# A change to a kernel

A Trainium2 kernel in raw Bass. Each change is traced through the code before it is run; then its result is given, and at the end why.

## The inputs

From the reference program:

~~~python
D_MODEL = 1024
BATCH = 1
SEQ = 512
DEPTH = 1
EPS = 1e-6
NEG_INF = -1e30
FORCE_SCORE = 1e4
N_BRANCH = 3
GMLP_WIDTH = 1024
GMLP_GROUPS = 4
GMLP_GROUP_DIM = GMLP_WIDTH // GMLP_GROUPS
GMLP_CHUNK = 128
NSA_HEADS = 16
NSA_KV_GROUPS = 4
NSA_HEAD_DIM = 64
NSA_HPG = NSA_HEADS // NSA_KV_GROUPS
NSA_Q_WIDTH = NSA_HEADS * NSA_HEAD_DIM
NSA_KV_WIDTH = NSA_KV_GROUPS * NSA_HEAD_DIM
CMP_BLOCK = 32
CMP_STRIDE = 16
CMP_HIDDEN = 256
SEL_BLOCK = 64
SEL_TOP_N = 16
WINDOW = 512
NSA_Q_CHUNK = 64
RNN_WIDTH = 1024
RNN_HEADS = 16
RNN_HEAD_DIM = RNN_WIDTH // RNN_HEADS
CONV_WIDTH = 4
LRU_C = 8.0
D_FF = -(-8 * D_MODEL // (3 * 256)) * 256
IN_SPLITS = (GMLP_WIDTH, GMLP_WIDTH, NSA_Q_WIDTH, 6 * NSA_KV_WIDTH, N_BRANCH * NSA_HEADS, RNN_WIDTH, RNN_WIDTH, N_BRANCH * D_MODEL)
D_IN = sum(IN_SPLITS)
DEPTH_2 = 2
HEAD_DIM = 64
N_HEADS_A = 8
N_HEADS_B = 8
N_KV_HEADS_B = 2
DILATED_BRANCHES = ((128, 1), (512, 4), (2048, 16))
WINDOW_B = 128
REL_BUCKETS = 32
RWKV_HEAD = 64
def setup_inputs(seed=0):
    out = dict(first_inputs(seed))
    for name, value in second_inputs(seed + 1).items():
        if name != "x":
            out[name + "_2"] = value
    return out
def setup_inputs(seed=0):
    import zlib
    import numpy as np
    out = dict(_drawn_inputs(seed))
    spreads = {}
    factors = {'gmlp_ln_b': 2.707,
     'nsa_pe_k': 8.0,
     'rnn_ba': 4.947,
     'rnn_bx': 3.595,
     'attn_sink_2': 8.0,
     'rk_gn_w_2': 2.744,
     'rk_gn_b_2': 6.57,
     'rk_w1_2': 6.127,
     'rk_w2_2': 5.954}
    for name, (base, spread) in spreads.items():
        noise = np.random.default_rng([zlib.crc32(name.encode()), seed]).standard_normal(out[name].shape)
        drawn = base * np.exp(spread * noise) if base else spread * noise
        out[name] = __import__('jax').numpy.asarray(drawn.astype(out[name].dtype))
    for name, factor in factors.items():
        out[name] = (out[name] * factor).astype(out[name].dtype)
    return out
~~~

## The kernel

This version passes the check below. Parts that the changes do not touch are left out, as marked.

~~~python
import math
import numpy as np
import concourse.bass as bass
from concourse import mybir
F32 = mybir.dt.float32
F32R = mybir.dt.float32r
BF16 = mybir.dt.bfloat16
ALU = mybir.AluOpType
ACT = mybir.ActivationFunctionType
AX = mybir.AxisListType
P = 128
S = 512
D = 1024
NB = D // P
QT = S // P
PIECE = 2048
UNIT = 1024
# ... lines 18 to 25 left out
NMLP = MLP // P
HMLP = NMLP // 2
# ... lines 28 to 37 left out
NSA_WIDE = 1280
# ... lines 39 to 53 left out
PIECES, PIECE0, SPLIT, SPLIT0 = [], {}, [], {}
# ... lines 55 to 57 left out
        SPLIT0[_name] = len(SPLIT)
# ... lines 59 to 72 left out
def before_in_ring(s):
    s -= 3
    while s >= 0 and not ringed(s):
        s -= 3
# ... lines 77 to 83 stand in the diff
        self.nc, self.sems, self.counts, self.values = nc, {}, {}, {}
        self.counting = True
# ... lines 86 to 91 left out
    def at(self, *event):
        if self.counting:
            return self.values.get(event)
        return self.values[event]
class Lane:
    def __init__(self, name, e, signals):
        self.name, self.e, self.signals, self.met, self.newest = name, e, signals, {}, None
    def wait_ge(self, mark):
        if mark is None or self.signals.counting:
            return
        sem, value = mark
        if self.met.get(sem.name, 0) < value:
            self.met[sem.name] = value
            self.e.wait_ge(sem, value)
    def up(self, name, *events, by=1):
        s = self.signals
        s.counts[name] = s.counts.get(name, 0) + by
        self.newest = (s.semaphore(name), s.counts[name])
        for event in events:
            s.values[event] = self.newest
        return self.newest[0], by
    def mark(self, *event):
        self.signals.values[event] = self.newest
# ... lines 115 to 122 left out
def memory(nc, I, out):
    g = Core()
    g.I, g.out, g.sig = I, out, Signals(nc)
    g.at = g.sig.at
    base = -(-nc.sbuf_base // 64) * 64
    g.psum = [nc.alloc_psum_tensor(f"bank{i}", [P, 512], F32) for i in range(4)]
    g.psum_pair = nc.alloc_psum_tensor("banks4_5", [P, 1024], F32)[:, :]
    g.psum += [g.psum_pair[:, 0:512], g.psum_pair[:, 512:1024]]
    g.psum += [nc.alloc_psum_tensor(f"bank{i}", [P, 512], F32) for i in range(6, 8)]
    g.bank_of, g.bank_last, g.turn, g.rotating = {}, {}, 0, ROT
    def area(name, at, n, dtype=F32):
        assert at + n <= (nc.sbuf_usable_end - base) // 4, (name, at, n)
        return nc.alloc_sbuf_tensor_at(name, [P, n], dtype, offset=base + 4 * at)[:, :]
# ... lines 136 to 143 left out
        t.name, t.weights, t.last, t.kt, t.nx, t.next = name, weights, weights[-1], kt, next_norm, next_weights
        t.out, t.gain, t.next_gain, t.parts, t.turned = out, gains[:, 0:D], gains[:, D:2 * D], parts, turned
        t.junk, t.stage = junk, stage
        return t
    class Shelf:
        def __init__(self, name, at, size):
            self.ap, self.top, self.size = area(name, at, size), 0, size
        def take(self, n):
            a = self.ap[:, self.top:self.top + n]
            self.top += n
            assert self.top <= self.size, (self.top, self.size)
            return a
        def take3(self, a, b):
            return three(self.take(a * b), b)
# ... lines 158 to 161 left out
    W0 = SLOT0 + 6 * UNIT
# ... lines 163 to 167 left out
    g.vec, at = {}, 0
    for name, n in VECS:
        g.vec[name] = g.vec_t[:, at:at + n]
        at += n
    g.ident, g.tri, g.bd, g.bdm = (k.take(P) for _ in range(4))
    g.eps = k.take(4)
    g.st = k.take3(QT, 8)
# ... lines 175 to 189 left out
    L.st = three(a.take(QT * 4), 4)
    L.uT = a.take3(NB, S)
    L.pre = Core()
    L.pre.nx, L.pre.out, L.pre.next_gain, L.pre.parts, L.pre.turned = "pre_mix", by_tokens(L.yB), L.yC[:, 0:2, :].rearrange(
        "p a b -> p (a b)"), L.hs, None
# ... lines 195 to 205 left out
    own = a.take(3 * NSA_WIDE)
# ... lines 207 to 279 left out
    for layer in range(2):
        M = Core()
        g.M.append(M)
        at = W0 + layer * 2 * NB * S
# ... lines 284 to 288 left out
    R = Core()
    g.R = R
    a = Shelf("rwkv", W0, 3 * NB * S + 4 * S)
    R.kv = a.take(2 * NB * S).rearrange("p (a b s) -> p a b s", a=2, s=S)
    R.rT = a.take3(NB, S)
    R.kT, R.vT = R.kv[:, 0], R.kv[:, 1]
    R.hT = R.vT
    R.lw, R.la = a.take(S), a.take(S)
    R.tg = a.take3(2, S)
# ... lines 298 to 307 stand in the diff
    R.LK = a.take(2048).rearrange("p (a u t) -> p a u t", a=2, t=CH)
    R.X = a.take3(2 * NCH, CH)
    lows = [area(f"scan_low{j}", SLOT0 + 3 * UNIT + (SPLIT0["w_ro"] + j) % 3 * UNIT, UNIT) for j in range(3)]
    R.Y, R.XT = three(lows[0], CH), [three(q, CH) for q in lows[1:]]
    a = Shelf("scan_head", W3 + 2 * NB * S, 2 * NB * S)
    R.eye, R.centre = a.take(CH), a.take(CH)
    R.rm = a.take(S)
    R.wd = [a.take3(2, P) for _ in range(2)]
    R.halves = a.take(48)
    R.w0h, R.a0h, R.ka2, R.omka = R.halves[:, 0:16], R.halves[:, 16:32], R.halves[:, 32:40], R.halves[:, 40:48]
    R.kkh = a.take(8)
    R.kk = a.take(S)
    R.sg, R.ta, R.kd = (a.take3(2, S) for _ in range(3))
    R.e1 = a.take(1056)
    ed = [R.e1[:, 522 * d:522 * d + 522] for d in range(2)]
    R.e0 = three(R.e1[:, 0:1044], 522)[:, :, 1:521].rearrange("p d (c t) -> p d c t", t=65)[:, :, :, 0:CH]
    R.e1s = [three(ed[0][:, 2:522], 65)[:, :, 0:CH], three(ed[1][:, 0:520], 65)[:, :, 0:CH]]
    R.wcs = [a.take3(2, NCH) for _ in range(3)]
    R.BB, R.KB = (a.take3(2, S) for _ in range(2))
    a = Shelf("scan_b", W3, 2 * NB * S)
    R.LM = [a.take3(2 * NCH, CH) for _ in range(2)]
    R.G1, R.TBK = [a.take3(2 * NCH, CH) for _ in range(2)], [a.take3(4 * NCH, CH) for _ in range(2)]
    R.TB, R.TK = [q[:, 0:2 * NCH] for q in R.TBK], [q[:, 2 * NCH:4 * NCH] for q in R.TBK]
    a = Shelf("scan_c", W3 + 4 * NB * S, END - W3 - 4 * NB * S)
    R.wg = [a.take3(2, P) for _ in range(2)]
    R.lm = a.take(2 * 6 * CH).rearrange("p (d l a) -> p d l a", d=2, l=6)
    R.mM = a.take(4 * CH).rearrange("p (d a t) -> p d a t", d=2, a=2)
    assert 48 <= a.top - 16 * CH and a.top <= 48 + 3 * S
    R.TV = [a.take3(NCH, CH) for _ in range(2)]
    R.U, R.SA, R.Sb, R.Sw = (a.take3(2, CH) for _ in range(4))
    R.oS, R.sq = a.take3(2, S), a.take(S)
    R.ys = pair("rwkv_y", W0, NB * S)
    heads_at = W3 + 2 * NB * S
    R.apart = {"ro_unit0": pair("ro_unit0", heads_at + 1208 + S, UNIT), "ro_unit2": pair("ro_unit2", W3 + 4 * UNIT, UNIT),
               "ro_unit3": pair("ro_unit3", W3, UNIT)}
    R.sqs = [R.sq, R.KB[:, 1, :]]
    late_rates = area("last_gate", W0 + 3 * NB * S, 2 * S)
    R.gates = {NB - 2: R.kd, NB - 1: three(late_rates, S)}
# ... lines 346 to 353 left out
    R.t = outcome("rwkv_out", ("w_ro",), NB, "mlp1", "w_m110", rwkv_out, rwkv_gains, g.M[1].hs, stage="rwkv_out")
# ... lines 355 to 359 left out
def bank(g, pe, key, i=None):
    if i is None:
        i = g.turn % g.rotating
        g.turn += 1
    if i in g.bank_last:
        pe.wait_ge(g.at("drained", g.bank_last[i]))
    g.bank_last[i] = key
    g.bank_of[key] = i
    return g.psum[i]
# ... lines 369 to 371 left out
def fence(g, lane, phase):
    for other in ("pe", "act", "dve", "pool"):
        lane.wait_ge(g.at("end", phase, other))
# ... lines 375 to 393 left out
def act_unit(g, act, s):
    piece, raw = raw_unit(g, s)
    act.wait_ge(g.at("landed", piece))
    if s in ENTRY:
        for event in entry_free(s):
            act.wait_ge(g.at(*event))
    elif before_in_ring(s) >= 0:
        act.wait_ge(g.at("unit_read", before_in_ring(s)))
    act.e.activation(halves(g, s)[0], raw, ACT.Copy).then_inc(*act.up("act_unit_high", ("high", s)))
def low_unit(g, lane, s):
    piece, raw = raw_unit(g, s)
    hi, lo = halves(g, s)
    lane.wait_ge(g.at("high", s))
    lane.e.tensor_tensor(lo, raw, hi.bitcast(F32), ALU.subtract).then_inc(*lane.up(f"{lane.name}_unit_low", ("low", s)))
# ... lines 408 to 435 left out
        ps = bank(g, pe, key)
# ... lines 437 to 458 left out
def pe_token_gemm(g, pe, name, sets, part, ready):
    for n in range(sets):
        banks = [bank(g, pe, (name, (n, qt))) for qt in range(QT)]
        for k in range(NB):
# ... lines 463 to 477 left out
            if k % 2 == 1:
                pe.mark("unit_read", s)
# ... lines 480 to 485 stand in the diff
        if f % 2 and s < GROUP_END[GROUP_OF[name]]:
# ... lines 487 to 537 left out
def pe_half_block(g, pe, t, nb, half):
    key, s, at = (t.next, nb), SPLIT0[t.next] + nb, 2 * P * half
    ps = g.psum[g.bank_of[key]] if half else bank(g, pe, key)
    pe.wait_ge(g.at("high", s))
    pe.wait_ge(g.at("low", s))
    for k in range(NB):
        hi, lo = (w[:, k * P:(k + 1) * P] for w in halves(g, s))
        xh, xl = (x[:, at:at + 2 * P] for x in cols(t.parts, k))
        for q in (2 * half, 2 * half + 1):
            pe.wait_ge(g.at("part_high", (t.nx, q, k // 4)))
            pe.wait_ge(g.at("part_low", (t.nx, q, k // 4)))
# ... lines 549 to 564 left out
def pe_out_gemm(g, pe, name, kt, part, ready, t=None):
    for n in range(2):
        banks = [bank(g, pe, (name, (n, q))) for q in range(QT)]
        late = LATE if t and n else 0
        for k, q in [(k, q) for k in range(kt - late) for q in range(QT)] + [(k, q) for q in range(QT) for k in range(kt - late, kt)]:
# ... lines 570 to 587 left out
            if f % 2 and q == QT - 1:
                pe.mark("unit_read", s)
    if t and t.nx:
        for q in (2, 3):
            pe_turn(g, pe, t, q)
def pe_turn(g, pe, t, q):
    for c in range(2):
# ... lines 595 to 601 stand in the diff
        act.wait_ge(g.at("gathered", t.name, n, q))
        if q >= 2 or n:
# ... lines 604 to 607 left out
    act.e.activation(dst, src, ACT.Square, accum_out=g.st[:, q, n:n + 1]).then_inc(*act.up("act_norm", ("squared", t.name, n, q)))
def act_out_root(g, act, t, q):
    act.wait_ge(g.at("squared", t.name, 1, q))
    act.wait_ge(g.at("first_mean", t.name, q))
    act.e.activation(g.st[:, q, 3:4], g.st[:, q, 1:2], ACT.Sqrt, scale=1.0 / D, bias=g.st[:, q, 2:3]).then_inc(
        *act.up("act_norm", ("root", t.name, q)))
def act_pre_root(g, act, t, q):
    act.e.activation(t.out[:, q, :], g.x[:, q, :], ACT.Square, accum_out=g.st[:, q, 5:6]).then_inc(*act.up("act_norm"))
    act.wait_ge(act.newest)
    act.e.activation(g.st[:, q, 6:7], g.st[:, q, 5:6], ACT.Sqrt, scale=1.0 / D, bias=g.eps[:, 0:1]).then_inc(
        *act.up("act_norm", ("root", t.nx, q)))
def turned_block(g, lane, t, q, c):
    return filled(g, lane, ("turned", t.nx, q, c))[:, :].rearrange("p (j t) -> p j t", t=P)
def turned_part(t, part, q, c):
# ... lines 622 to 635 stand in the diff
def turned_events(nx, k):
    return [(part, (nx, q, k // 4)) for q in range(QT) for part in ("part_high", "part_low")]
def act_seam(g, act, t, steps):
    for what, i in steps:
        if what == "unit":
            act_unit(g, act, i)
        else:
            act_out_square(g, act, t, *i)
    act.e.activation(g.st[:, 0, 3:4], g.eps[:, 0:1], ACT.Sqrt).then_inc(*act.up("act_norm"))
    act.wait_ge(act.newest)
    for q in range(QT):
# ... lines 647 to 650 left out
        act.wait_ge(g.at("stream_new", t.name, q))
# ... lines 652 to 655 left out
def act_out(g, act, t):
    for what, i in out_steps(t.last, t.kt, True):
        if what == "unit":
            act_unit(g, act, i)
        else:
            act_out_square(g, act, t, *i)
    units = list(first_units(t.next)) if t.next else []
    for q in range(QT):
        act_out_square(g, act, t, 1, q)
        act_out_root(g, act, t, q)
        if not t.nx:
# ... lines 667 to 679 stand in the diff
    dve.wait_ge(g.at("first_part", t.name, n, q))
    dve.e.tensor_tensor(out, out, ps[:, :], ALU.add).then_inc(
# ... lines 682 to 689 left out
def dve_first_mean(g, dve, t, q):
    dve.wait_ge(g.at("squared", t.name, 0, q))
    dve.e.tensor_scalar(g.st[:, q, 2:3], g.st[:, q, 0:1], 1.0 / D, EPS, ALU.mult, ALU.add).then_inc(
        *dve.up("dve_norm", ("first_mean", t.name, q)))
def dve_stream(g, dve, t, q):
    dve.wait_ge(g.at("root", t.name, q))
    dve.e.reciprocal(g.st[:, q, 4:5], g.st[:, q, 3:4]).then_inc(*dve.up("dve_norm"))
# ... lines 697 to 700 left out
    dve.e.scalar_tensor_tensor(x, t.out[:, q, :], g.st[:, q, 4:5], x, ALU.mult, ALU.add).then_inc(
        *dve.up("dve_stream", ("stream_new", t.name, q)))
def dve_normed(g, dve, t, q):
# ... lines 704 to 709 stand in the diff
    for what, i in steps:
        if what == "unit":
            low_unit(g, dve, i)
# ... lines 713 to 729 left out
def dve_out(g, dve, t):
# ... lines 731 to 739 left out
    units = list(first_units(t.next)) if t.next else []
    for q in range(QT):
        if t.junk:
            dve_out_sum(g, dve, t, 1, q)
        if t.nx and q:
# ... lines 745 to 762 stand in the diff
    pool.wait_ge(g.at("gains", t.name))
# ... lines 764 to 767 left out
def first_part_copies(g, lane, t):
    for what, i in out_steps(t.weights[0], t.kt, False):
        if what == "unit":
            act_unit(g, lane, i) if lane.name == "act" else low_unit(g, lane, i)
        elif turns(i[1]) == lane.name:
            key = (t.weights[0], i)
            drain_copy(g, lane, key, t.out[:, i[1], half_of(i[0])], filled(g, lane, key)[:, :], ("first_part", t.name, *i))
# ... lines 775 to 782 left out
def drain_copy(g, lane, key, dst, src, *events, last=True):
    events = events + ((("drained", key),) if last else ())
    if lane.name == "act":
        return lane.e.activation(dst, src, ACT.Copy).then_inc(*lane.up("act_drained", *events))
    return lane.e.tensor_copy(dst, src).then_inc(*lane.up("dve_drained", *events))
# ... lines 788 to 791 left out
def pe_front(g, pe):
# ... lines 793 to 800 left out
    for fb in range(NB):
        ps = bank(g, pe, ("mixed", fb))
# ... lines 803 to 806 left out
        m.then_inc(*pe.up("pe_mixed", ("filled", ("mixed", fb))))
    end(g, pe, "front")
def act_front(g, act):
# ... lines 810 to 812 left out
    units = first_units("w_v")
# ... lines 814 to 828 left out
        half, qt = i
# ... lines 830 to 832 left out
    for what, i in gemm_steps("w_u", NB, range(NB)):
# ... lines 834 to 838 left out
        if i < QT:
            act.wait_ge(g.at("centred", i))
            act.wait_ge(act.newest)
            act.e.activation(L.sqs, L.V[:, i, :], ACT.Square, accum_out=L.st[:, i, 1:2]).then_inc(*act.up("act_ln"))
        if i == QT - 1:
            act.wait_ge(act.newest)
            act.e.activation(L.st[:, :, 2], L.st[:, :, 1], ACT.Sqrt, scale=1.0 / D, bias=g.eps[:, 0:1]).then_inc(
                *act.up("act_ln", ("deviations",)))
    end(g, act, "front")
def dve_front(g, dve):
    L, st = g.L1, g.L1.st
    dve.wait_ge(g.at("first_gain"))
    units = first_units("w_v")
# ... lines 852 to 866 left out
        for qt in range(QT):
# ... lines 868 to 870 left out
    dve.e.tensor_tensor(st[:, :, 0], sums[:, 0], sums[:, 1], ALU.add).then_inc(*dve.up("dve_ln"))
    dve.wait_ge(dve.newest)
    dve.e.tensor_scalar(st[:, :, 0], st[:, :, 0], 1.0 / D, None, ALU.mult).then_inc(*dve.up("dve_ln"))
    dve.wait_ge(dve.newest)
    for qt in range(QT):
        dve.e.tensor_scalar(L.V[:, qt, :], L.V[:, qt, :], st[:, qt, 0:1], None, ALU.subtract).then_inc(
            *dve.up("dve_ln", ("centred", qt)))
    for what, i in gemm_steps("w_u", NB, range(NB)):
# ... lines 879 to 881 left out
        if i == QT - 1:
            dve.wait_ge(g.at("deviations"))
            dve.e.reciprocal(st[:, :, 3], st[:, :, 2]).then_inc(*dve.up("dve_ln"))
            dve.wait_ge(dve.newest)
        if i >= QT:
            qt = i - QT
            dve.e.scalar_tensor_tensor(L.V[:, qt, :], L.V[:, qt, :], st[:, qt, 3:4], L.lng, ALU.mult, ALU.mult).then_inc(
# ... lines 889 to 891 left out
    for fb in range(NB):
        dve.wait_ge(g.at("u", fb))
        ps = filled(g, dve, ("mixed", fb))
        dve.e.tensor_tensor(L.yA[:, fb, :].rearrange("p (n t) -> p n t", t=P), ps[:, :].rearrange("p (n t) -> p n t", t=P),
                            L.bsB[:, fb // 2, :].unsqueeze(1).broadcast_to((P, QT, P)), ALU.add).then_inc(
            *dve.up("dve_drained", ("drained", ("mixed", fb))))
# ... lines 898 to 900 left out
def pool_front(g, pool):
    L, I = g.L1, g.I
    pool.e.memset(g.eps[:, 0:1], EPS).then_inc(*pool.up("pool_set"))
    pool.e.memset(g.eps[:, 1:2], GN_EPS).then_inc(*pool.up("pool_set", ("eps",)))
    pool.e.dma_start(L.pre.next_gain, I["gains"][0, :].partition_broadcast(P)).then_inc(*pool.up("first_gain_landed", ("first_gain",), by=16))
    pool.e.dma_start(g.ident, I["ident"][:, :]).then_inc(*pool.up("ident_landed", ("ident",), by=16))
    pool.wait_ge(g.at("landed", 0))
    for dst, src in ((g.vec_t, I["vecs"][:, :]), (g.tri, I["tri"][:, :]), (g.bd, I["bd"][:, :])):
        pool.e.dma_start(dst, src).then_inc(*pool.up("consts_landed", ("consts",), by=16))
    for dst, src in ((L.lng, I["ln_g"][0, :].partition_broadcast(P)), (L.lnb, I["ln_b"][0, :].partition_broadcast(P)),
                     (L.wsT, I["wsT"].rearrange("p (a b) -> p a b", b=P)),
                     (L.bsB, I["bs"][0, :].partition_broadcast(P).rearrange("p (a b) -> p a b", b=P))):
        pool.e.dma_start(dst, src).then_inc(*pool.up("ln_landed", ("ln_consts",), by=16))
# ... lines 914 to 921 left out
    ps = bank(g, pe, "gates")
# ... lines 923 to 932 left out
    ps = bank(g, pe, "gates_t")
    pe.wait_ge(g.at("drained", "gates"))
    for qt in range(QT):
# ... lines 936 to 951 left out
def act_nsa_in(g, act):
# ... lines 953 to 964 left out
    for what, i in gemm_steps("w_kv", NB, range(8)):
        if what == "unit":
            act_unit(g, act, i)
        elif turns(i) == "act":
            for n, (dst, src) in enumerate(kv_parts(L, i, filled(g, act, ("w_kv", i)))):
                drain_copy(g, act, ("w_kv", i), dst, src, last=n == 3)
    ps = filled(g, act, "gates_t")
# ... lines 972 to 974 left out
def dve_nsa_in(g, dve):
# ... lines 976 to 984 left out
    for what, i in gemm_steps("w_kv", NB, range(8)):
        if what == "unit":
            low_unit(g, dve, i)
        elif turns(i) == "dve":
            for n, (dst, src) in enumerate(kv_parts(L, i, filled(g, dve, ("w_kv", i)))):
                drain_copy(g, dve, ("w_kv", i), dst, src, last=n == 3)
            if i == 6:
                drain_copy(g, dve, "gates", L.gT[0:48, :], filled(g, dve, "gates")[0:48, :])
    end(g, dve, "nsa_in")
def pool_nsa_in(g, pool):
    L, I = g.L1, g.I
    fence(g, pool, "front")
    pool.e.dma_start(L.gw, I["w_gate"][:, :]).then_inc(*pool.up("gate_w_landed", ("gate_w_loaded",), by=16))
    pool.e.dma_start(L.w2, I["w_cmp2"].rearrange("p (a b c) -> p a b c", a=2, b=2)).then_inc(
        *pool.up("w2_landed", ("w2_loaded",), by=16))
    pool.e.dma_start(L.cneg, I["cneg"].rearrange("p (a b) -> p a b", b=NCMP)).then_inc(*pool.up("cneg_landed", by=16))
    pool.e.dma_start(L.rv, I["rowvalid"][:, :]).then_inc(*pool.up("cneg_landed", ("cneg_loaded",), by=16))
# ... lines 1002 to 1029 left out
    ps = bank(g, pe, "kc")
# ... lines 1031 to 1041 left out
    ps = bank(g, pe, "vc")
# ... lines 1043 to 1049 left out
    for qt in range(QT):
        ps = bank(g, pe, ("cmp", qt))
# ... lines 1052 to 1061 left out
        ps = filled(g, act, ("hid", c))
# ... lines 1063 to 1071 left out
    for qt in range(QT):
        act.wait_ge(g.at("cmp_shifted", qt))
        act.e.activation(L.Pc[:, qt], L.Pc[:, qt], ACT.Exp).then_inc(*act.up("act_cmp_exp", ("cmp_exp", qt)))
    for qt in (1, 3):
# ... lines 1076 to 1082 left out
    ps = filled(g, dve, "kc")
# ... lines 1084 to 1091 left out
    for qt in range(QT):
        ps = filled(g, dve, ("cmp", qt))
# ... lines 1094 to 1097 left out
    for qt in range(QT):
# ... lines 1099 to 1108 left out
    for qt in range(QT):
        dve_compress_weights(g, dve, qt)
    for qt in (0, 2):
# ... lines 1112 to 1134 left out
    at = 0
# ... lines 1136 to 1173 left out
    for qt, at in score_blocks(i):
        for ps in banks:
            end_of = at + (qt + 1) * P
            pe.e.matmul(ps[:, end_of - P:end_of], L.identb, L.maskb, start=at == 0, stop=False, skip_group_check=True)
    for qt, at in score_blocks(i):
# ... lines 1179 to 1186 left out
        for par, ps in enumerate(banks):
# ... lines 1188 to 1193 left out
        ps = bank(g, pe, ("pt", n, i, par))
        for kt, at in weight_blocks(i):
# ... lines 1196 to 1205 left out
    for kt, at in weight_blocks(i):
# ... lines 1207 to 1215 left out
        ps = bank(g, pe, ("cpt", hh, par))
        for qt in range(QT):
# ... lines 1218 to 1229 left out
    for qt in range(QT):
# ... lines 1231 to 1253 left out
        ps = filled(g, act, ("score", n, i, par))
        act.wait_ge(g.at("maximum", n, par, SCORE_SETS[i][-1]))
        for qt, at in score_blocks(i):
# ... lines 1257 to 1294 left out
        ps = filled(g, dve, ("score", n, i, par))
        if n >= 3:
            dve.wait_ge(g.at("weights_read", n - 3))
        for qt, at in score_blocks(i):
# ... lines 1299 to 1312 left out
    for qt in range(2):
# ... lines 1314 to 1344 left out
        for qt in (3, 2):
# ... lines 1346 to 1355 left out
        ps = bank(g, pe, ("ri", nb, j))
# ... lines 1357 to 1374 left out
        at = j * NB + nb
# ... lines 1376 to 1506 left out
def pool_rglru(g, pool):
    L, I = g.L1, g.I
# ... lines 1509 to 1571 left out
    ps = filled(g, dve, key)
# ... lines 1573 to 1690 left out
    ps = bank(g, pe, "vb")
    pe.wait_ge(g.at("drained", ("w_a2", 13)))
    for qt in range(QT):
# ... lines 1694 to 1750 left out
    for qt in range(QT - 1):
        dve_attn_weighted(g, dve, 0, qt)
    for qt in (0, 2):
# ... lines 1754 to 1763 left out
        at = half_of(half)
        ps = filled(g, dve, ("bv", half))
        dve.e.tensor_tensor(A.bv[0:16, at], ps[0:16, :], A.mask[0:16, at], ALU.add).then_inc(
            *dve.up("dve_drained", ("drained", ("bv", half)), ("bv",)))
def pool_attn_in(g, pool):
    A, I = g.A, g.I
# ... lines 1770 to 1792 left out
def pe_attn_scores(g, pe, n, i):
# ... lines 1794 to 1798 left out
    for qt, at in attn_blocks(n, i):
        a0, a1 = keys(n, qt)
        for par, ps in enumerate(banks):
# ... lines 1802 to 1807 left out
        ps = bank(g, pe, ("apt", n, i, par))
        for kt, at in attn_blocks(n, i):
# ... lines 1810 to 1814 left out
def pe_attn_values(g, pe, n, i, o):
# ... lines 1816 to 1818 left out
    for kt, at in attn_blocks(n, i):
        _, a0, a1 = queries(n, kt)
# ... lines 1821 to 1826 left out
    for qt in range(QT):
# ... lines 1828 to 1844 left out
def act_attn_exps(g, act, n, i):
    A = g.A
    m = A.nm[:, n % 3]
    for qt, _ in attn_blocks(n, i):
        a0, a1 = keys(n, qt)
# ... lines 1850 to 1858 left out
def apt_copy(g, lane, n, i, par):
# ... lines 1860 to 1866 left out
    drain_copy(g, lane, key, attn_slot(g, n, i, par)[:, 0:w], filled(g, lane, key)[:, 0:w], key)
def attn_part(g, lane, n):
    return ("w_ao", n), filled(g, lane, ("ao", n))[:, :], cols(g.A.os, n)
def dve_attn_low(g, dve, n):
    low_part(g, dve, *attn_part(g, dve, n))
    dve.mark("drained", ("ao", n))
# ... lines 1873 to 1890 left out
def dve_attn_scores(g, dve, n, i):
    A = g.A
    for par in range(2):
        for qt, at in attn_blocks(n, i):
            a0, a1 = keys(n, qt)
# ... lines 1896 to 1953 left out
def pool_attn_bias(g, pool, n):
    sc = g.I["scratch"]
    for par in range(2):
# ... lines 1957 to 1959 left out
        pool.e.dma_start(g.A.BT[2 * (n % 3) + par], src).then_inc(*pool.up(f"bias_landed{n % 3}{par}", ("bias", n, par), by=16))
# ... lines 1961 to 1999 left out
def act_mlp(g, act, layer):
    M, nm = g.M[layer], f"mlp{layer}"
    fence(g, act, MLP_AFTER[layer])
    for j in range(2):
        name = f"w_m1{layer}{j}"
        for what, i in gemm_steps(name, NB, range(HMLP)):
# ... lines 2006 to 2008 left out
            if i >= 2 or j:
                act.wait_ge(g.at("relu_read", layer, *((j, i - 2) if i >= 2 else (j - 1, HMLP - 2 + i))))
            act.e.activation(M.relu[i % 2], filled(g, act, (name, i))[:, :], ACT.Relu).then_inc(
                *act.up("act_relu", ("relu", layer, j, i), ("drained", (name, i))))
            act.wait_ge(g.at("squared", layer, j, i))
            if j:
                act.wait_ge(g.at("hids_read", layer, 0))
            high_part(g, act, ("hid", layer, j, i), M.square[i % 2], cols(M.hids, i))
        if j == 0:
# ... lines 2018 to 2026 stand in the diff
            if what == "unit":
                low_unit(g, dve, i)
                continue
            q, x = M.relu[i % 2], M.square[i % 2]
            dve.wait_ge(g.at("relu", layer, j, i))
            if i >= 2 or j:
                for event in split_events(("hid", layer) + ((j, i - 2) if i >= 2 else (j - 1, HMLP - 2 + i))):
                    dve.wait_ge(g.at(*event))
            dve.e.tensor_tensor(x, q, q, ALU.mult).then_inc(*dve.up("dve_squared", ("squared", layer, j, i), ("relu_read", layer, j, i)))
            low_part(g, dve, ("hid", layer, j, i), x, cols(M.hids, i))
# ... lines 2037 to 2040 left out
def pool_mlp(g, pool, layer):
    M = g.M[layer]
    fence(g, pool, MLP_AFTER[layer])
# ... lines 2044 to 2049 stand in the diff
NARROW = {1: ("w_rw", 1), 4: ("w_ra", 1), 5: ("w_rg1", 2)}
BESIDE = {0: (1, 2), 2: (4, 3), 3: (5, None)}
# ... lines 2052 to 2054 left out
    for _ in range(done[nb] - (done[nb - 1] if nb else 0)):
        next(first, None)
# ... lines 2057 to 2062 stand in the diff
    for k in range(NB):
        for nb, ps in zip(blocks, banks):
# ... lines 2065 to 2075 left out
            elif nb == blocks[-1]:
                m.then_inc(*pe.up("pe_part"))
# ... lines 2078 to 2083 stand in the diff
            pe_side_gemm(g, pe, name, range(2), part, ready)
        pe_gemm(g, pe, name, NB, range(2 if c == 0 else 0, NB), lambda nb, k: part(k), lambda nb, k: ready(k),
                after=(lambda nb: early(pe, first, nb)) if c == 3 else None)
        small = BESIDE[c][0]
        pe_side_gemm(g, pe, NARROW[small][0], range(NARROW[small][1]), lambda k: mix_parts(g, small, k),
                     lambda k: split_events(("mix", small, k)), after=lambda k: pe.mark("mix_read", small, k))
    end(g, pe, "rwkv_in")
# ... lines 2091 to 2097 stand in the diff
        if before[0] is not None:
            act.wait_ge(g.at("part_low", ("mix",) + before))
    elif c == 1:
        act.wait_ge(g.at("x_kept"))
    else:
        act.wait_ge(g.at("part_low", ("mix", {4: 1, 5: 4}[c], k)))
    act.e.activation(mix_sum(g, c, k), R.hT[:, k, :], ACT.Copy, scale=R.own[:, m:m + 1]).then_inc(*act.up("act_mix", ("mix_own", c, k)))
def act_mix_high(g, act, c, k):
    act.wait_ge(g.at("mix_sum", c, k))
    if c == 3:
        act.wait_ge(g.at("filled", ("w_rr", NB - 1)))
    if c in NARROW:
        before = (c, k - 3) if k >= 3 else ({4: 1, 5: 4}.get(c), (6, 7, 5)[k])
# ... lines 2111 to 2113 left out
def dve_mix_sum(g, dve, c, k):
    R, m = g.R, 8 * c + k
    mp, mn, hT, q = g.vec["mu_prev"], g.vec["mu_next"], R.hT, mix_sum(g, c, k)
    for qt in range(QT):
        dve.wait_ge(g.at("stream", qt, k // 4))
    dve.wait_ge(g.at("mix_own", c, k))
    dve.e.scalar_tensor_tensor(q[:, 1:S], hT[:, k, 0:S - 1], mp[:, m:m + 1], q[:, 1:S], ALU.mult, ALU.add).then_inc(*dve.up("dve_mix"))
    dve.wait_ge(dve.newest)
    dve.e.scalar_tensor_tensor(q[:, 0:S - 1], hT[:, k, 1:S], mn[:, m:m + 1], q[:, 0:S - 1], ALU.mult, ALU.add).then_inc(
# ... lines 2123 to 2128 stand in the diff
            act_mix_own(g, act, other, k)
# ... lines 2130 to 2132 left out
def act_wide_block(g, act, c, nb):
    name = WIDE[c][0]
    if c == 3:
        act.wait_ge(g.at("mix_sum", BESIDE[c][0], nb))
    drain_copy(g, act, (name, nb), {0: g.R.rT, 2: g.R.kT, 3: g.R.vT}[c][:, nb, :], filled(g, act, (name, nb))[:, :])
    if wide_unit(name, nb) is not None:
# ... lines 2139 to 2150 stand in the diff
        for i in range(NB):
            if i + 1 < NB:
# ... lines 2153 to 2157 left out
            if wide is not None:
# ... lines 2159 to 2167 left out
        for what, i in gemm_steps(name, NB, range(n)):
            if what == "unit":
                act_unit(g, act, i)
                continue
            ps = filled(g, act, (name, i))
            dst, f = {1: (R.lw, ACT.Tanh), 4: (R.la, ACT.Copy), 5: (R.tg[:, i, :], ACT.Sigmoid)}[small]
            act.e.activation(dst, ps[:, :], f).then_inc(*act.up("act_drained", ("drained", (name, i))))
# ... lines 2175 to 2189 stand in the diff
            if i < NB:
                dve_mix_sum(g, dve, small, i)
            if wide is not None and i < NB:
                dve_mix_sum(g, dve, wide, i)
            if i == NB:
                if wide is not None:
# ... lines 2196 to 2209 left out
        for what, i in gemm_steps(name, NB, range(n)):
            if what == "unit":
                low_unit(g, dve, i)
    for _ in range(4):
        next(first)
# ... lines 2215 to 2222 stand in the diff
    pool.e.memset(R.e1, 1.0).then_inc(*pool.up("pool_set", ("e1_set",)))
    for k in range(NB - 3, NB):
        for event in split_events(("mix", 3, k)):
            pool.wait_ge(g.at(*event))
    for dst, src in ((R.lm, I["levels"].rearrange("p (d l a) -> p d l a", d=2, l=6)),
                     (R.mM, I["maskM"].rearrange("p (d a t) -> p d a t", d=2, a=2))):
        pool.e.dma_start(dst, src).then_inc(*pool.up("scan_landed", ("scan_consts",), by=16))
# ... lines 2230 to 2239 left out
def pe_heads(pe, out, left, right, start=True, stop=True, cross=0):
    for h in range(2):
        rows, to = slice(64 * h, 64 * h + 64), slice(64 * (h ^ cross), 64 * (h ^ cross) + 64)
# ... lines 2243 to 2248 left out
def pe_quarter(pe, out, left, right, frm, to, start=True, stop=True):
# ... lines 2250 to 2290 left out
def pe_head(g, pe, b):
    R = g.R
# ... lines 2293 to 2295 left out
    ps = bank(g, pe, ("kk2", b))
# ... lines 2297 to 2300 left out
    for d in range(2):
        own, other = slice(64 * d, 64 * d + 64), slice(64 - 64 * d, 128 - 64 * d)
        ps = bank(g, pe, ("decay_in", b, d))
        pe.e.matmul(ps[:, :], R.wd[b % 2][own, 0, :], lw[own], start=True, stop=True, skip_group_check=True).then_inc(
            *pe.up("pe_head", ("filled", ("decay_in", b, d))))
        ps = bank(g, pe, ("rate_in", b, d))
# ... lines 2307 to 2311 left out
def act_head(g, act, b):
    R = g.R
# ... lines 2314 to 2321 left out
    act.e.activation(R.kk, R.kT[:, b, :], ACT.Square, scale=g.vec["k_k"][:, b:b + 1]).then_inc(*act.up("act_head", ("kk_square", b)))
# ... lines 2323 to 2327 left out
    act.e.activation(R.kk, R.kk, ACT.Exp, scale=-0.5).then_inc(*act.up("act_head", ("kk_inverse", b)))
    yield
    for d in range(2):
        at = slice(8 * d + b, 8 * d + b + 1)
# ... lines 2332 to 2343 left out
    act.e.activation(R.kd, R.ta, ACT.Identity, scale=R.ka2[:, b:b + 1], bias=R.omka[:, b:b + 1]).then_inc(*act.up("act_head", ("kd_factor", b)))
# ... lines 2345 to 2355 left out
    for d in range(2):
        last = R.e1s[d][:, :, 0:1] if d else R.e1s[d][:, :, CH - 1:CH]
        act.e.activation(R.wcs[b % 3][:, d, :].unsqueeze(2), last, ACT.Copy).then_inc(*act.up("act_head", ("wc", b)))
    yield
    act.e.activation(R.sg, R.sg, ACT.Exp, scale=DECAY).then_inc(*act.up("act_head", ("e2", b)))
    yield
def dve_head(g, dve, b):
# ... lines 2363 to 2407 left out
    dve.e.scalar_tensor_tensor(R.kd, both(rT), g.vec["r_k"][:, b:b + 1], R.kd, ALU.mult, ALU.mult).then_inc(*dve.up("dve_head", ("bonus_in", b)))
# ... lines 2409 to 2449 left out
def act_rows(g, act, b):
# ... lines 2451 to 2453 left out
    for d in range(2):
        for e in range(2):
            key = ("tbk", b, d, e)
            drain_copy(g, act, key, (R.TB, R.TK)[e][o][:, 8 * d:8 * d + 8, :], packed(filled(g, act, key)[:, :]), key)
# ... lines 2458 to 2896 left out
def ro_free(unit):
    b = NB - 1
    turned = ("filled", ("xt", b, 5, 1))
# ... lines 2900 to 3060 left out
def pe_program(g, pe):
    pe.wait_ge(g.at("ident"))
# ... lines 3063 to 3129 left out
def sp_scan(g, sp):
    R = g.R
    src = g.I["rk2"].rearrange("p (a n) -> p a n", a=4)
    def load(b, name, dst, a):
        sp.e.dma_start(dst[b % 2], src[:, a:a + 2, b * P:(b + 1) * P]).then_inc(*sp.up(f"{name}_landed{b % 2}", (name, b), by=16))
# ... lines 3135 to 3151 left out
def sp_program(g, sp):
    for q in range(QT):
        sp.e.dma_start(g.x[:, q, :], g.I["x"][q * P:(q + 1) * P, :]).then_inc(*sp.up(f"x_first_landed{q}", ("x_loaded", q), by=16))
    units = {}
# ... lines 3156 to 3160 left out
    for i in order:
# ... lines 3162 to 3175 left out
        sp.e.dma_start(g.slots[i % RING][:, 0:n], g.I[name][:, a:a + n]).then_inc(*sp.up(f"weights_landed{i % RING}", ("landed", i), by=16))
    for q in range(QT):
        sp.wait_ge(g.at("stream_new", "mlp1_out", q))
        sp.e.dma_start(g.out[q * P:(q + 1) * P, :], g.x[:, q, :]).then_inc(*sp.up("out_stored", ("out",), by=16))
# ... lines 3180 to 3234 left out
def _layout(x):
# ... lines 3236 to 3274 left out
    for n, s in (("w_rr", "rk_w_r_2"), ("w_rk", "rk_w_k_2"), ("w_rv", "rk_w_v_2")):
# ... lines 3276 to 3281 left out
    o["bs"] = a["gmlp_bs"].reshape(1, -1)
    o["rnn_wa"], o["rnn_wx"] = a["rnn_wa"][0], a["rnn_wx"][0]
# ... lines 3284 to 3290 stand in the diff
    import concourse.bacc as bacc
    from concourse.bass_utils import run_bass_kernel_spmd
    nc = bacc.Bacc("TRN2", target_bir_lowering=False, num_devices=1)
    arrays = _layout(inputs)
    I = {n: nc.dram_tensor(f"in_{n}", a.shape, mybir.dt.from_np(a.dtype), kind="ExternalInput").ap()
         for n, a in arrays.items()}
    I["kept_x"] = nc.dram_tensor("kept_x", (S, D), F32, kind="Internal").ap()
    I["scratch"] = nc.dram_tensor("scratch", (16, 1024), F32, kind="Internal").ap()
# ... lines 3299 to 3302 left out
~~~

## The check

Each version is built for the chip and then run in the instruction-level simulator with its race detector on. The run must end, and the outputs must be finite and agree with the reference within bounds. A version can fail by a data race, a semaphore race, a deadlock, NaN or inf, wrong values, a read of memory that it has not written, or a refusal by the build. The simulator fills memory that was never written with NaN and refuses most reads of bytes that still belong to an earlier tile.

## Change 1, to the kernel above

~~~diff
--- before.py
+++ after.py
@@ -77,7 +77,7 @@
     return s
 VECS = [("conv_w", 32), ("conv_b", 8), ("rnn_ba", 8), ("rnn_bx", 8), ("rnn_lam", 8), ("pe_k", 16), ("pe_v", 16),
         ("mu_prev", 48), ("mu_next", 48), ("k_k", 8), ("k_a", 8), ("r_k", 8), ("gn_w", 8), ("gn_b", 8),
-        ("w0", 16), ("a0", 16)]
+        ("w0", 16), ("a0", 16), ("rk_gain", 8)]
 NVEC = sum(n for _, n in VECS)
 class Signals:
     def __init__(self, nc):
@@ -298,10 +298,13 @@
     W3 = W0 + a.size
     R.mixes = [pair(f"mix{j}", W3 + 2 * j * NB * S, NB * S) for j in range(2)]
     a = Shelf("rwkv_in", W3 + 4 * NB * S, 48 + 3 * S)
-    R.own = a.take(48)
+    a.take(48)
     R.raw = [a.take(S) for _ in range(3)]
     R.small = pair("mix_small", W3 + 4 * NB * S + a.size, 3 * S)
     R.kept = three(x_area, S)
+    a = Shelf("rwkv_own", W3 + 4 * NB * S + 48 + 3 * S + 2 * 3 * S, 48 + QT * P)
+    R.own, R.scaled = a.take(48), a.take3(QT, P)
+    R.diag = area("rwkv_diag", W0, 3 * len(ON_PE) * P).rearrange("p (k a f) -> p k a f", a=3, f=P)
     R.AR = [g.slots[(PIECE0["w_ro"] + (j + 1) % 3) % RING].rearrange("p (d c a t) -> p d c a t", d=2, a=2, t=CH) for j in range(3)]
     R.BR = [x_area[:, 2048 * j:2048 * (j + 1)].rearrange("p (a u t) -> p a u t", a=2, t=CH) for j in range(2)]
     a = Shelf("scan_a", SLOT0, 3 * UNIT)
@@ -480,6 +483,9 @@
 GAINS = {"pre_mix": 0, "merge": 1, "pre_ffn": 2, "ffn": 3, "attn": 4, "attn_out": 5, "mlp0": 6, "mlp0_out": 7, "rwkv": 8, "rwkv_out": 9,
          "mlp1": 10, "mlp1_out": 11}
 LATE = 6
+ON_PE = (5, 6, 7)
+def by_pe(c, k):
+    return c == 0 and k in ON_PE
 def out_steps(name, kt, last):
     for f in range(2 * kt):
         s = SPLIT0[name] + f // 2 + 3
@@ -595,7 +601,11 @@
         ps = bank(g, pe, ("turned", t.nx, q, c))
         pe.wait_ge(g.at("normed", t.nx, q))
         for j in range(4):
-            m = pe.e.transpose(ps[:, j * P:(j + 1) * P], t.out[:, q, (4 * c + j) * P:(4 * c + j + 1) * P], g.ident)
+            at, to = slice((4 * c + j) * P, (4 * c + j + 1) * P), ps[:, j * P:(j + 1) * P]
+            if t.turned is not None:
+                m = pe.e.matmul(to, g.x[:, q, at], g.R.scaled[:, q, :], start=True, stop=True, skip_group_check=True)
+            else:
+                m = pe.e.transpose(to, t.out[:, q, at], g.ident)
         m.then_inc(*pe.up("pe_turned", ("filled", ("turned", t.nx, q, c))))
 def act_out_square(g, act, t, n, q):
     if t.junk:
@@ -622,14 +632,13 @@
     return part.rearrange("p (k t) -> p k t", t=S)[:, 4 * c:4 * c + 4, q * P:(q + 1) * P]
 def act_turned(g, act, t, q):
     if t.turned is not None:
-        drain_copy(g, act, ("turned", t.nx, q, 0), t.turned[:, 0:4, q * P:(q + 1) * P], turned_block(g, act, t, q, 0), ("stream", q, 0))
+        for c in range(2):
+            drain_copy(g, act, ("turned", t.nx, q, c), t.turned[:, 4 * c:4 * c + 4, q * P:(q + 1) * P], turned_block(g, act, t, q, c),
+                       ("stream", q, c))
         return
     for c in range(2):
         high_part(g, act, (t.nx, q, c), turned_block(g, act, t, q, c), [turned_part(t, p, q, c) for p in t.parts])
 def dve_turned(g, dve, t, q):
-    if t.turned is not None:
-        drain_copy(g, dve, ("turned", t.nx, q, 1), t.turned[:, 4:8, q * P:(q + 1) * P], turned_block(g, dve, t, q, 1), ("stream", q, 1))
-        return
     for c in range(2):
         low_part(g, dve, (t.nx, q, c), turned_block(g, dve, t, q, c), [turned_part(t, p, q, c) for p in t.parts])
         dve.mark("drained", ("turned", t.nx, q, c))
@@ -667,13 +676,14 @@
             continue
         if q >= 2:
             act_turned(g, act, t, q - 2)
-            act_unit(g, act, units[q - 2])
+        if q == 3:
+            act_unit(g, act, units[0])
         act.wait_ge(g.at("stream_new", t.name, q))
         act_pre_root(g, act, t, q)
     if t.nx:
         act_turned(g, act, t, 2)
+        act_unit(g, act, units[1])
         act_turned(g, act, t, 3)
-        act_unit(g, act, units[2])
 def dve_out_sum(g, dve, t, n, q):
     out = t.out[:, q, half_of(n)]
     ps = filled(g, dve, (t.last, (n, q)))
@@ -704,6 +714,9 @@
     dve.wait_ge(g.at("root", t.nx, q))
     dve.e.reciprocal(g.st[:, q, 7:8], g.st[:, q, 6:7]).then_inc(*dve.up("dve_norm"))
     dve.wait_ge(dve.newest)
+    if t.turned is not None:
+        dve.e.tensor_scalar(g.R.scaled[:, q, :], g.ident, g.st[:, q, 7:8], None, ALU.mult).then_inc(*dve.up("dve_normed", ("normed", t.nx, q)))
+        return
     dve.e.scalar_tensor_tensor(t.out[:, q, :], g.x[:, q, :], g.st[:, q, 7:8], t.next_gain, ALU.mult, ALU.mult).then_inc(
         *dve.up("dve_normed", ("normed", t.nx, q)))
 def dve_seam(g, dve, t, steps):
@@ -745,18 +758,13 @@
             dve_normed(g, dve, t, q - 1)
         dve_out_gain(g, dve, t, 1, q)
         dve_stream(g, dve, t, q)
-        if t.nx and q >= 2:
-            dve_turned(g, dve, t, q - 2)
     if t.nx:
+        low_unit(g, dve, units[0])
         dve_normed(g, dve, t, 3)
-        low_unit(g, dve, units[0])
-        dve_turned(g, dve, t, 2)
-        dve_turned(g, dve, t, 3)
-        for s in units[1:]:
-            low_unit(g, dve, s)
+        low_unit(g, dve, units[1])
 def pool_gains(g, pool, t):
     for dst, name in ((t.gain, t.name), (t.next_gain, t.nx)):
-        if name:
+        if name and name != "rwkv":
             pool.e.dma_start(dst, g.I["gains"][GAINS[name], :].partition_broadcast(P)).then_inc(
                 *pool.up("gains_landed", ("gains", t.name), by=16))
 def pool_out(g, pool, t):
@@ -2018,9 +2026,22 @@
             first_part_copies(g, act, M.t)
     act_out(g, act, M.t)
     end(g, act, nm)
+def dve_mix_vectors(g, dve):
+    R = g.R
+    prev, nxt = g.vec["mu_prev"], g.vec["mu_next"]
+    factor = g.vec["rk_gain"].unsqueeze(1).broadcast_to((P, 6, NB))
+    dve.e.tensor_tensor(R.own, prev, nxt, ALU.add).then_inc(*dve.up("dve_mix"))
+    dve.wait_ge(dve.newest)
+    dve.e.tensor_scalar(R.own, R.own, -1.0, 1.0, ALU.mult, ALU.add).then_inc(*dve.up("dve_mix"))
+    dve.wait_ge(dve.newest)
+    for q in (R.own, prev, nxt):
+        q = q.rearrange("p (c k) -> p c k", k=NB)
+        dve.e.tensor_tensor(q, q, factor, ALU.mult).then_inc(*dve.up("dve_mix", ("own",)))
 def dve_mlp(g, dve, layer):
     M, nm = g.M[layer], f"mlp{layer}"
     fence(g, dve, MLP_AFTER[layer])
+    if layer == 0:
+        dve_mix_vectors(g, dve)
     for j in range(2):
         name = f"w_m1{layer}{j}"
         for what, i in gemm_steps(name, NB, range(HMLP)):
@@ -2044,6 +2065,13 @@
     if layer == 0:
         pool.wait_ge(g.at("unit_read", SPLIT0["w_m100"]))
     pool_gains(g, pool, M.t)
+    if layer == 0:
+        pool.wait_ge(g.at("own"))
+        pool.wait_ge(g.at("filled", ("w_m101", HMLP - 1)))
+        for n, k in enumerate(ON_PE):
+            for j, q in enumerate((g.R.own, g.vec["mu_prev"], g.vec["mu_next"])):
+                pool.e.tensor_scalar(g.R.diag[:, n, j], g.ident, q[:, k:k + 1], None, ALU.mult).then_inc(
+                    *pool.up("pool_diagonals", ("mix_diagonals",)))
     pool_out(g, pool, M.t)
     end(g, pool, f"mlp{layer}")
 WIDE = {0: ("w_rr", 0), 2: ("w_rk", 1), 3: ("w_rv", 0)}
@@ -2057,6 +2085,8 @@
 def mix_parts(g, c, k):
     return cols(g.R.mixes[WIDE[c][1]], k) if c in WIDE else cols(g.R.small, k % 3)
 def mix_sum(g, c, k):
+    if by_pe(c, k):
+        return g.psum[g.bank_of[("mix_bank", k)]][:, :]
     return g.R.raw[k % 3] if c in WIDE else g.R.kept[:, k, :]
 def pe_side_gemm(g, pe, name, blocks, part, ready, after=None):
     banks = [bank(g, pe, (name, nb)) for nb in blocks]
@@ -2078,6 +2108,16 @@
         if after:
             after(k)
 def pe_rwkv_in(g, pe, first):
+    for n, k in enumerate(ON_PE):
+        ps, h, d = bank(g, pe, ("mix_bank", k)), g.R.hT[:, k, :], g.R.diag[:, n]
+        pe.wait_ge(g.at("mix_diagonals"))
+        for q in range(QT):
+            pe.wait_ge(g.at("stream", q, k // 4))
+        pe.e.matmul(ps[:, :], d[:, 0], h, start=True, stop=False, skip_group_check=True)
+        pe.e.matmul(ps[:, 1:S], d[:, 1], h[:, 0:S - 1], start=False, stop=False, skip_group_check=True)
+        pe.e.matmul(ps[:, 0:S - 1], d[:, 2], h[:, 1:S], start=False, stop=True, skip_group_check=True).then_inc(
+            *pe.up("pe_mix_sum", ("filled", ("mix_bank", k))))
+        pe.mark("mix_sum", 0, k)
     for c, (name, _) in WIDE.items():
         part, ready = (lambda k: mix_parts(g, c, k)), (lambda k: split_events(("mix", c, k)))
         if c == 0:
@@ -2091,7 +2131,7 @@
 def act_mix_own(g, act, c, k):
     R, m = g.R, 8 * c + k
     for qt in range(QT):
-        act.wait_ge(g.at("stream", qt, k // 4))
+        act.wait_ge(g.at("stream", qt, k // 4 if c in WIDE else 1))
     act.wait_ge(g.at("own"))
     if c in WIDE:
         before = (c, k - 3) if k >= 3 else ({2: 0, 3: 2}.get(c), (6, 7, 5)[k])
@@ -2123,6 +2163,8 @@
         *dve.up("dve_mix", ("mix_sum", c, k)))
 def dve_mix_low(g, dve, c, k):
     low_part(g, dve, ("mix", c, k), mix_sum(g, c, k), mix_parts(g, c, k))
+    if by_pe(c, k):
+        dve.mark("drained", ("mix_bank", k))
 def act_mix_owns(g, act, c, k):
     for other in BESIDE[c]:
         if other is not None:
@@ -2139,12 +2181,13 @@
         act_unit(g, act, wide_unit(name, nb))
 def act_rwkv_in(g, act, first):
     R = g.R
-    fence(g, act, "mlp0")
     for k in range(NB + 2):
-        if k < NB:
+        if k < NB and not by_pe(0, k):
             act_mix_own(g, act, 0, k)
         if k >= 2:
             act_mix_high(g, act, 0, k - 2)
+        if k == 4:
+            act_unit(g, act, SPLIT0["w_rr"] + 2)
     for c, (name, _) in WIDE.items():
         small, wide = BESIDE[c]
         act_mix_owns(g, act, c, 0)
@@ -2175,15 +2218,12 @@
     end(g, act, "rwkv_in")
 def dve_rwkv_in(g, dve, first):
     R = g.R
-    fence(g, dve, "mlp0")
-    dve.e.tensor_tensor(R.own, g.vec["mu_prev"], g.vec["mu_next"], ALU.add).then_inc(*dve.up("dve_mix"))
-    dve.wait_ge(dve.newest)
-    dve.e.tensor_scalar(R.own, R.own, -1.0, 1.0, ALU.mult, ALU.add).then_inc(*dve.up("dve_mix", ("own",)))
     for k in range(NB + 1):
-        if k < NB:
+        if k < NB and not by_pe(0, k):
             dve_mix_sum(g, dve, 0, k)
         if k:
             dve_mix_low(g, dve, 0, k - 1)
+    low_unit(g, dve, SPLIT0["w_rr"] + 2)
     for c, (name, _) in WIDE.items():
         small, wide = BESIDE[c]
         for i in range(NB + 1):
@@ -2215,8 +2255,10 @@
     end(g, dve, "rwkv_in")
 def pool_rwkv_in(g, pool, first):
     R, I = g.R, g.I
+    for q in range(QT):
+        pool.wait_ge(g.at("stream_new", "mlp0_out", q))
+        pool.e.dma_start(I["kept_x"][q * P:(q + 1) * P, :], g.x[:, q, :]).then_inc(*pool.up("x_stored", ("x_kept",), by=16))
     fence(g, pool, "mlp0")
-    pool.e.dma_start(I["kept_x"].rearrange("(q p) d -> p q d", p=P), g.x).then_inc(*pool.up("x_stored", ("x_kept",), by=16))
     pool.wait_ge(g.at("filled", ("w_rk", NB - 1)))
     for dst, src in ((R.eye, I["eyes"][:, 0:CH]), (R.centre, I["eyes"][:, CH:P]), (R.rm, I["starts"][0, :].partition_broadcast(P))):
         pool.e.dma_start(dst, src).then_inc(*pool.up("head_landed", ("head_consts",), by=16))
@@ -3284,7 +3326,8 @@
     src = {"conv_w": "rnn_conv_w", "conv_b": "rnn_conv_b", "rnn_ba": "rnn_ba", "rnn_bx": "rnn_bx",
            "rnn_lam": "rnn_lam", "pe_k": "nsa_pe_k", "pe_v": "nsa_pe_v",
            "mu_prev": "rk_mu_prev_2", "mu_next": "rk_mu_next_2", "k_k": "rk_k_k_2", "k_a": "rk_k_a_2",
-           "r_k": "rk_r_k_2", "gn_w": "rk_gn_w_2", "gn_b": "rk_gn_b_2", "w0": "rk_w0_2", "a0": "rk_a0_2"}
+           "r_k": "rk_r_k_2", "gn_w": "rk_gn_w_2", "gn_b": "rk_gn_b_2", "w0": "rk_w0_2", "a0": "rk_a0_2", "rk_gain": "rk_gain"}
+    a["rk_gain"] = a["norm_g_2"][1, 0:1]
     o["vecs"] = np.ascontiguousarray(np.concatenate([_vec(a[src[n]]) for n, _ in VECS], 1))
     return o
 def kernel(**inputs):
~~~

### Trace

1. Hunks, in order.
- `VECS`: adds `rk_gain` (8 words), so `g.vec_t` is 8 words wider.
- `memory`: `R.own` moves to offset 48+3S+6S = 4656 past `W3 + 4*NB*S`; `R.scaled` (512 words) follows it. `R.diag` (3·3·128 = 1152 words) is put at `W0`.
- `ON_PE`, `by_pe`: blocks 5, 6, 7 of mix 0.
- `pe_turn`: for `t.turned`, a matmul of `g.x` with `R.scaled`.
- `act_turned`/`dve_turned`: act drains both halves.
- `act_out`/`dve_out`: units reordered, the third left out, `dve_turned` calls removed.
- `dve_normed`: writes `R.scaled` in place of `t.out`.
- `pool_gains`: skips the "rwkv" row.
- `dve_mix_vectors`, called in `dve_mlp` layer 0; diagonals built in `pool_mlp`.
- `mix_sum`, `pe_rwkv_in`: three PSUM banks hold mix sums.
- `act_mix_own`, `dve_mix_low`, `act_rwkv_in`, `dve_rwkv_in`: waits, marks, removed fences, unit 2.
- `pool_rwkv_in`: four stores of x ahead of the fence.
- `_layout`: the gain vector.

2. Is the algebra intact? `matmul(to, g.x[:, q, at], scaled)` gives out[d, n] = sum over p of x[p, d]·ident[p, n]·rstd[p] = x[n, d]·rstd[n], a transposed block without gain. The gain is per feature. `dve_mix_vectors` forms own = 1 − (prev + next) first, then multiplies own, prev and next by `factor`, broadcast over six groups of eight. The index `m = 8*c + k` agrees with "(c k)". GAINS puts "rwkv" at row 8, with four rows for each of two layers, so `norm_g_2[1, 0:1]` agrees. The building of the `gains` array is left out. Equality holds.

3. Are the vectors ready? The two chained DVE ops each have a `dve.wait_ge(dve.newest)`. The three multiplies touch disjoint tensors, and `("own",)` takes the last one's count, so a wait on it covers all three. Act waits `own`; `dve_mix_sum` waits `mix_own`, which follows. Pool waits `own`.

4. Does `R.own` collide with scan buffers loaded early? With CH = 64 and NCH = 8, scan_c takes wg 512, lm 768, mM 256 (1536), TV 1024, U/SA/Sb/Sw 512, oS 1024 and sq 512, ending at 4608. Own starts at 4656. The small pair runs from 1584 to 4656. `R.own` is disjoint from both. In mlp0 the bytes are first written after `fence(g, dve, MLP_AFTER[layer])`; the placement of M's other buffers is in left-out lines, so overlap there cannot be decided.

5. Diagonals at `W0`, with M[0] based at `W0 + 0`. Could they overwrite the MLP input split? Pool waits `filled ("w_m101", HMLP - 1)`, the last matmul group that reads the input. Could `t.out` lie there? `first_part_copies` writes `t.out` after j = 0, while the j = 1 GEMM still needs the input, so it cannot share the input's bytes. `R.hT` is `R.kv[:, 1]`, at W0+4096, above 1152. `R.kT` overlaps the diagonals and is first written from a filled `w_rk`, later on PE than the mix matmuls, and MATMULs complete in program order. The pool operands are SBUF fp32, so no PSUM rule is touched. Where the junk output of the squares lies is left out.

6. `pe_turn` reads `g.x`. RAW: `normed` follows `root`, which follows `stream_new`. WAR: the next writer of `x_area` is `act_mix_own` with c = 1 into `R.kept`. It waits `x_kept` and now `("stream", qt, 1)` for all four qt. Each stream(q, 1) is act's drain of PE's second group, so all PE reads of x are finished. c = 4 chains through `part_low (mix, 1, k)`. The x stores each wait `stream_new(q)`; four increments of 16 are awaited at the full 64, so no partial count can satisfy the wait wrongly.

7. `act_out`/`dve_out` by hand. DVE q=1: normed(0); q=2: normed(1); q=3: normed(2), stream(3). Act q=2: turned(0); q=3: turned(1), unit 0, then pre_root(3). DVE then runs `low_unit(units[0])`, whose high already precedes pre_root(3), and then normed(3). Act's turned(2) needs normed(2), already issued; unit 1 follows; turned(3) needs normed(3). DVE's last `low_unit(units[1])` waits for a high placed before turned(3), while normed(3) is ahead of it on DVE. There is no cycle.
Do other stages lose their low parts? `dve_out` no longer calls `dve_turned`. The printed caller of `act_out` is `act_mlp`, and mlp1_out has no next norm. Callers for the other stages are left out; `dve_seam` and `act_seam` are the alternative. Nothing printed shows a stage losing parts.

8. Unit 2: act converts it at k == 4, DVE lowers it after the mix loop. PE needs it at nb = 2, after the side GEMM of blocks 0 and 1. Its ring predecessor belongs to mlp0, already read. Act's wait at k = 4 does not depend on the mix output. Closed.

9. PSUM mix sums. `start=True` covers all 512 columns, so the two 511-column matmuls accumulate onto set bits; columns 0 and 511 get no term from the missing neighbour. Each output fits one bank. Only the last has `then_inc`, and `pe.mark("mix_sum", 0, k)` carries that count. Act copies the high part after it. DVE's low part needs that high part, and `dve.mark("drained", ("mix_bank", k))` releases the bank after both readers. The bank comes from `bank(...)`, which waits for the previous drain. Can PE starve? The side GEMM's k = 5..7 parts need only act and DVE, which need no later PE result. `mix_banks` are waited on again only by later blocks.

10. `R.raw` reuse. k = 0..4 use slots 0, 1, 2, 0, 1; k = 3 and 4 wait for (0, 0) and (0, 1). c = 2 with k = 0, 1, 2 waits on low parts (0, 6), (0, 7), (0, 5). DVE makes these after (0, 3), (0, 4), (0, 2), the true last users. Safe.

11. Removed fences on act and DVE. The first new writes are `R.raw` and `mixes[0]`. Act first waits stream(q, 0) for all q. stream(3, 0) implies PE finished every out-GEMM matmul, and normed(3) on DVE, which follows all its reads of `t.out` and the gains. What DVE does later in mlp0 is only a unit's low part in the ring. Act waits for its own junk writes (`squared` in `act_out_root`, `act.newest` in `act_pre_root`), and DVE writes only after an act event. Pool's diagonals are covered by PE's `mix_diagonals`; `pool_out` is partly left out, though its gain work must precede the stream. DVE's mix ops wait `stream` and `mix_own`. The suspicion closes.

12. Skipped gain row: `normed` no longer uses `t.next_gain` when `turned` is set, and `("gains", t.name)` is still recorded by the first row. The drained events of both turned halves now come from `drain_copy` on act, whose keys match what `bank` asks for.

13. Weighing: no fault follows from the printed lines. The riskiest new access is PE reading `g.x` while its bytes are soon reused as `R.kept`; the `("stream", qt, k // 4 if c in WIDE else 1)` wait closes it. What remains is the unseen layout around own, scaled and diag during mlp0. The forecast is a pass.

Verdict before the run: it passes the check (chance of passing: 80 in 100).

### Result

The version passed the check. It also gave the right result on a Trainium2 chip.

## Why change 1 passed

A near version deadlocked:

~~~text
DeadlockException: Deadlock detected!
simulate(): machine quiescent with 7 timeline(s) still parked — deadlock:
  Core 0: DVE waits for PE, PE waits for ACT, ACT waits for DVE.
  Core 0: DVE is stuck at I-22991 (TensorTensor, kernel.py:903): pe_mixed (Sem103) is 8 and must be >= 9. PE I-9715 (Matmult, kernel.py:2118) would add 1, but comes 8138 instructions after I-743, where PE is stuck; 2 more instructions would add to it.
[cut]
~~~

From that version to this one:

~~~diff
--- before.py
+++ after.py
@@ -2072,5 +2072,5 @@
             for j, q in enumerate((g.R.own, g.vec["mu_prev"], g.vec["mu_next"])):
                 pool.e.tensor_scalar(g.R.diag[:, n, j], g.ident, q[:, k:k + 1], None, ALU.mult).then_inc(
-                    *pool.up("pool_diagonals", ("diagonals",)))
+                    *pool.up("pool_diagonals", ("mix_diagonals",)))
     pool_out(g, pool, M.t)
     end(g, pool, f"mlp{layer}")
@@ -2087,5 +2087,5 @@
 def mix_sum(g, c, k):
     if by_pe(c, k):
-        return g.psum[g.bank_of[("mixed", k)]][:, :]
+        return g.psum[g.bank_of[("mix_bank", k)]][:, :]
     return g.R.raw[k % 3] if c in WIDE else g.R.kept[:, k, :]
 def pe_side_gemm(g, pe, name, blocks, part, ready, after=None):
@@ -2110,6 +2110,6 @@
 def pe_rwkv_in(g, pe, first):
     for n, k in enumerate(ON_PE):
-        ps, h, d = bank(g, pe, ("mixed", k)), g.R.hT[:, k, :], g.R.diag[:, n]
-        pe.wait_ge(g.at("diagonals"))
+        ps, h, d = bank(g, pe, ("mix_bank", k)), g.R.hT[:, k, :], g.R.diag[:, n]
+        pe.wait_ge(g.at("mix_diagonals"))
         for q in range(QT):
             pe.wait_ge(g.at("stream", q, k // 4))
@@ -2117,5 +2117,5 @@
         pe.e.matmul(ps[:, 1:S], d[:, 1], h[:, 0:S - 1], start=False, stop=False, skip_group_check=True)
         pe.e.matmul(ps[:, 0:S - 1], d[:, 2], h[:, 1:S], start=False, stop=True, skip_group_check=True).then_inc(
-            *pe.up("pe_mixed", ("filled", ("mixed", k))))
+            *pe.up("pe_mix_sum", ("filled", ("mix_bank", k))))
         pe.mark("mix_sum", 0, k)
     for c, (name, _) in WIDE.items():
@@ -2165,5 +2165,5 @@
     low_part(g, dve, ("mix", c, k), mix_sum(g, c, k), mix_parts(g, c, k))
     if by_pe(c, k):
-        dve.mark("drained", ("mixed", k))
+        dve.mark("drained", ("mix_bank", k))
 def act_mix_owns(g, act, c, k):
     for other in BESIDE[c]:
~~~

The place most easily broken is the name of the new PSUM sums. Events are looked up by name: `up` runs `s.values[event] = self.newest`, and `at` returns `self.values[event]`, so one name recorded twice keeps one mark. That rule comes from the code.

`pe_front` already owns `("mixed", fb)` for the eight values of fb and signals on `pe_mixed`. The near version recorded `("filled", ("mixed", k))` again in `pe_rwkv_in` for k = 5, 6, 7, on the same semaphore. The front's waits for those blocks therefore took the late marks 9, 10 and 11.

The message agrees: DVE is parked on a TensorTensor, likely the front's add into `L.yA` at fb = 5. `pe_mixed` is 8, must be at least 9, and the Matmult that would add 1 lies 8138 instructions after the one where PE is stuck. Two more would add, for k = 6 and 7. `dve.mark("drained", ("mixed", k))` reused the front's drain name as well; the message does not show which event holds PE or ACT.

In the passing version `("mix_bank", k)` and `pe_mix_sum` leave the front's marks alone. `mix_sum`, the bank call, the fill and the drain mark all use the new key. Bank release still follows both readers: DVE's low part waits for act's high part, and the drain mark follows it.

The trace in hindsight. The forecast was right, but no step asked whether a new event name was already taken. Step 9 came nearest: it followed the fill, the two readers and the drain of `("mix_bank", k)`, yet never compared that key with the front's `("mixed", fb)`. Steps 6, 7, 10 and 11 close the other risks by order.

Steps 2, 4, 5, 7 and 11 leaned on left-out lines: the `gains` array, M's buffers, the junk output, the callers of `dve_out`, and part of `pool_out`. The pass in the simulator settles these for the tested program. The chip result was also right, which the separate run on Trainium2 shows. The near version on a chip: not run.

To carry over. When a change adds events to a kernel that stores marks by name in one table, search every phase for each new key and semaphore name, because a reused key can turn an early wait into a wait for a much later instruction.
